# A change to a kernel

A Trainium2 kernel in raw Bass. Each change is traced through the code before it is run; then its result is given, and at the end why.

## The inputs

From the reference program:

~~~python
D_MODEL = 1024
BATCH = 1
SEQ = 256
DEPTH = 2
HEAD_DIM = 64
MIX_HALF = D_MODEL // 2
SGU_GROUPS = 4
SGU_WIDTH = MIX_HALF
SGU_GROUP_DIM = SGU_WIDTH // SGU_GROUPS
CHUNK = 128
DIFF_HEADS = MIX_HALF // (2 * HEAD_DIM)
DIFF_QK = DIFF_HEADS * 2 * HEAD_DIM
DIFF_V = DIFF_HEADS * 2 * HEAD_DIM
Q_BLOCK = 128
DIL_PAIRS = ((128, 1), (512, 4), (2048, 16))
DIL_GROUPS = len(DIL_PAIRS)
DIL_HEADS = MIX_HALF // HEAD_DIM
DIL_WIDTH = DIL_HEADS * HEAD_DIM
WIN_BLOCK = 128
CONV_WIDTH = MIX_HALF
CONV_K = 31
EVEN_IN = 2 * SGU_WIDTH + 2 * DIFF_QK + DIFF_V
ODD_IN = 2 * DIL_GROUPS * DIL_WIDTH + DIL_WIDTH + 2 * CONV_WIDTH
MIX_OUT = SGU_WIDTH + DIFF_V
N_EVEN = (DEPTH + 1) // 2
N_ODD = DEPTH // 2
N_EXPERTS = 16
N_EXPERT_GROUPS = 4
EXPERTS_PER_GROUP = N_EXPERTS // N_EXPERT_GROUPS
TOP_K = 2
EXPERT_FF = D_MODEL // 2
RMS_EPS = 1e-6
LN_EPS = 1e-5
kernel_name = 'hybrid_sgu_diffattn_dilated_conformer_moe'
~~~

The reference program's inputs, by name, type and shape:

~~~text
x: float32 [1, 256, 1024]
c: float32 [1, 1024]
norm1_g: float32 [2, 1024]
norm2_g: float32 [2, 1024]
ada_w: float32 [2, 1024, 6144]
ada_b: float32 [2, 6144]
ev_w_in: float32 [1, 1024, 2560]
ev_w_out: float32 [1, 1024, 1024]
sgu_ln_g: float32 [1, 512]
sgu_ln_b: float32 [1, 512]
sgu_w: float32 [1, 4, 128, 128]
sgu_b: float32 [1, 4, 128]
lam_q1: float32 [1, 64]
lam_k1: float32 [1, 64]
lam_q2: float32 [1, 64]
lam_k2: float32 [1, 64]
diff_subln_g: float32 [1, 128]
od_w_in: float32 [1, 1024, 4608]
od_w_out: float32 [1, 1024, 1024]
conv_w: float32 [1, 31, 512]
conv_b: float32 [1, 512]
conv_ln_g: float32 [1, 512]
conv_ln_b: float32 [1, 512]
router_w: float32 [1024, 16]
router_b: float32 [16]
moe_w_gu: float32 [2, 16, 1024, 1024]
moe_w_down: float32 [2, 16, 512, 1024]
final_g: float32 [1024]
~~~

## The kernel

This version passes the check below. Parts that the changes do not touch are left out, as marked.

~~~python
from contextlib import ExitStack
import concourse.bass as bass
from concourse import mybir
ALU = mybir.AluOpType
ACT = mybir.ActivationFunctionType
AX = mybir.AxisListType.X
F32 = mybir.dt.float32
F32R = mybir.dt.float32r
I32 = mybir.dt.int32
P = 128
D = 1024
KC = D // P
T = 2
PANELS = 7
POS = 16
SLOTS = 64
W = 512
BIG = 1e34
# ... lines 19 to 21 left out
C_C, C_NG, C_ADAB, C_CONVB, C_CLG, C_CLB = 0, 8, 40, 136, 140, 144
C_CONVW = 148
C_SGUB = C_CONVW + 4 * TAPS
C_RW = C_SGUB + 4
C_ALL = C_RW + KC * 16
# ... lines 27 to 34 stand in the diff
FIRST, SECOND = 4, 5
RANKS = [0, 1, 12, 2, 3, 6, 7, 8, 9, 10, 11, 4, 5]
# ... lines 37 to 88 left out
def t_at(l, *use):
    return l * len(T_USES) + T_USES.index(use) + 1
FIRST_ADA = [0, 2, 1, 3]
PRE = [[("ada", 0), ("ada", 2), ("in", "v"), ("in", "q"), ("ada", 1), ("ada", 3), ("ada", 4), ("ada", 5), ("in", "k"),
# ... lines 93 to 99 stand in the diff
BODY_AT = [PRE_AT[0] + len(PRE[0]), PRE_AT[1] + len(PRE[1])]
class Place:
    def __init__(self, at):
        self.slot = at % PANELS
        self.before = at // PANELS
        self.landed = 16 * (self.before + 1)
# ... lines 106 to 113 stand in the diff
class Turn:
# ... lines 115 to 120 left out
NORM_ROOT = [1, 6, 7, 9, 10]
# ... lines 122 to 128 stand in the diff
        h0 = 4 * j if t == 0 else 2 * (j - 2)
        return t, slice(h0, h0 + nh), nh, nk
    h0 = j if t == 0 else 4 * ((j - 2) // 2) + (j - 2) % 2
    return t, slice(h0, h0 + 2 * nh - 1, 2), nh, nk
def heads_of(s):
    return list(range(s.start, s.stop, s.step or 1))
def trunk(nc, x, cols, rows, router_b, ada_w, ev_w_in, ev_w_out, sgu_w, od_w_in, od_w_out, w_gu, w_down,
          final_g, out):
    ctx = ExitStack()
    with ctx:
        def sb(name, shape, dt=F32):
            return ctx.enter_context(nc.sbuf_tensor(name, shape, dt))
        def sem(name):
            return ctx.enter_context(nc.semaphore(name))
# ... lines 143 to 149 left out
        col = sb("col", [P, C_ALL])
# ... lines 151 to 153 left out
        dist = sb("dist", [P, 4, 2 * P])
# ... lines 155 to 157 left out
        HEAD, TAIL = 7168, 5632
# ... lines 159 to 166 left out
        with nc.sbuf_tensor("tail", [P, TAIL], F32) as tail:
            pass
        bank = [ctx.enter_context(nc.psum_tensor(f"bank{b}", [P, 512], F32)) for b in range(8)]
        mixT = xh[:, :, :].rearrange("p t (a n) -> p (t a) n", n=2 * P)
        def panel(s):
            return ring[:, s, :].rearrange("p (c n) -> p c n", c=KC)
        def view(off, *dims, base=scr):
            n = 1
            for d in dims:
                n *= d
            if base is scr and off >= HEAD:
                base, off = tail, off - HEAD
            v = base[:, off:off + n]
            if len(dims) == 2:
                v = v.rearrange("p (a b) -> p a b", a=dims[0])
            if len(dims) == 3:
                v = v.rearrange("p (a b c) -> p a b c", a=dims[0], b=dims[1])
            if len(dims) == 4:
                v = v.rearrange("p (a b c d) -> p a b c d", a=dims[0], b=dims[1], c=dims[2])
            return v
        sm = lambda off, *dims: view(off, *dims, base=small)
# ... lines 188 to 190 left out
        scale = lambda l, s, c: mod[:, l, 24 * s + 8 + c:24 * s + 9 + c]
# ... lines 192 to 197 left out
        nslope = sm(80, 2, 8)
        qscale = sm(96, 4)
        lamrow = sm(100, 8)
        lam_t = sm(108, 4)
        mx = sm(112, 2, 8)
        nm_ev = sm(128, 2, 8)
        den_ev = sm(144, 2, 8)
# ... lines 205 to 212 stand in the diff
        mv = sm(412, 4)
# ... lines 214 to 233 left out
        qT = [view(0, 4, 256), view(1024, 4, 256)]
        kT = [view(2048, 4, 256), view(3072, 4, 256)]
        vv = view(4096, 2, 512)
        idx = view(7168, 256).bitcast(I32)
# ... lines 238 to 245 left out
        acc_odd = [gb[:, 0, 0:W], gb[:, 0, W:2 * W]]
        acc_experts = acc_odd + [gb[:, 1, W:2 * W], view(512, W)]
        ROW_BANK = [bank[b] for b in (4, 5, 7, 4, 4, 5)]
        def acc_of(j):
            return (acc_even if j // 2 % 2 == 0 else acc_odd)[j % 2]
        sg = gb[:, 1, :].rearrange("p (c n) -> p c n", c=4)
        glu = view(5120, 4, 286)
# ... lines 253 to 259 stand in the diff
        pcur = [slots[:, k] for k in range(2)]
        pg = [view(512 * k, 2, 2 * P) for k in range(2)]
        pt = [view(1024 + 512 * k, 2, 2 * P) for k in range(2)]
# ... lines 263 to 288 left out
        panel_done = [sem(f"panel_done{s}") for s in range(PANELS)]
# ... lines 290 to 292 left out
        const_step, consts, dist_i, dist_done, sguw_masked = (sem(n) for n in (
            "const_step", "consts", "dist_i", "dist_done", "sguw_masked"))
# ... lines 295 to 299 left out
        quarter, xh_dve = sem("quarter"), sem("xh_dve")
# ... lines 301 to 306 left out
        turn_full, turn_free = sem("turn_full"), sem("turn_free")
        misc_full, misc_free = sem("misc_full"), sem("misc_free")
        fill_act = [sem("fill_act0"), sem("fill_act1")]
        fill_dve = [sem("fill_dve0"), sem("fill_dve1")]
        score_done, score_out, p_ready, a_ready, lam_part = (sem(n) for n in (
# ... lines 312 to 314 left out
            "vn_ready", "sgu_mixed", "aout_ready", "bout_ready"))
# ... lines 316 to 321 stand in the diff
        ov_in = [sem(f"over_in{l}") for l in range(2)]
# ... lines 323 to 349 left out
        def split(l, b):
            return (BLOCKS - 1) * l + b + 1
        def nth(l, b):
            return BLOCKS * l + b + 1
        FILLS = [[("in", n, h) for n, _ in EV_ORDER for h in range(2)] + [("out", j, t) for j in range(2) for t in range(2)],
                 [("in", n, h) for n, _ in OD_ORDER for h in range(2)] + [("out", j, t) for j in range(2) for t in range(2)]]
        DVE_EMPTIES = [{0, 1}, {"a", 0, 1}]
        def emptied(l, f):
            mine = FILLS[l][f][1] in DVE_EMPTIES[l]
            n = sum((FILLS[l][g][1] in DVE_EMPTIES[l]) == mine for g in range(f + 1))
            return (fill_dve if mine else fill_act)[l], n
        def wait_fill(eng, l, f):
            pl = pre_place(l, FILLS[l][f][:2])
            eng.wait_ge(panel_done[pl.slot], pl.done)
        def fill_bank(f, l=1):
            return bank[f % 4] if l else bank[4 + f] if f < 2 else bank[(f - 2) % 4]
        block = ctx.enter_context(nc.Block())
        @block.sync
        def _(sp):
# ... lines 369 to 372 left out
            def load_pre(l):
                offs = dict(EV_ORDER if l == 0 else OD_ORDER)
                for k, (kind, n) in enumerate(PRE[l]):
# ... lines 376 to 380 left out
                    else:
                        src = out_v[l][:, :, n * W:(n + 1) * W]
                    load(pl, panel(pl.slot), src, PRE_AT[l] + k >= PANELS)
                    if l == 0 and k == 4:
                        sp.dma_start(sgw, sgu_w[0].rearrange("g t s -> t g s")).then_inc(sguw_in, 16)
                    if l == 0 and k == 5:
                        sp.dma_start(row, rows.partition_broadcast(P)).then_inc(rows_in, 16)
                        sp.dma_start(rb_row[:, :], router_b.partition_broadcast(P)).then_inc(rb_in, 16)
            def load_front(l, n, expert):
                src = gu_v[l][1, expert]
                for c in range(4):
                    sp.dma_start(front[n][c], src[:, c * D:(c + 1) * D]).then_inc(front_in[n], 16)
            def load_body(l):
                e = {k: k for k in range(NATURAL)}
                for at, (kind, k) in enumerate(BODY[l]):
# ... lines 396 to 401 stand in the diff
                        load_front(l, 1, 1)
                    if (kind, k) == ("D", NATURAL):
                        sp.wait_ge(front_done, 3 * l + 2)
# ... lines 405 to 409 left out
                    if k not in e:
                        if k == NATURAL:
                            sp.wait_ge(order_ready, l + 1)
# ... lines 413 to 510 left out
        def _(pe):
# ... lines 512 to 519 left out
            def transposes(blocks, which=None, rows_=P):
                which = which or turn
                b = bank[6] if which is turn else bank[7]
                take(which)
                for k, src in enumerate(blocks):
                    ins = pe.transpose(b[:, k * P:(k + 1) * P], src, ident[:, :])
                give(which, ins)
# ... lines 527 to 562 left out
            def ada_sum(acc, pl):
                take(misc)
                pe.wait_ge(panel_done[pl.slot], pl.done)
                ins = column_sums(bank[7], 0, acc, ones[:, 0:1])
                give(misc, ins)
# ... lines 568 to 613 left out
            def gate_rows(l, s, halves=(0, 1)):
                for h in halves:
                    take(misc)
                    for m in range(4):
                        c = 24 * s + 16 + 4 * h + m
                        ins = pe.matmul(bank[7][:, m * P:(m + 1) * P], mod[:, l, c:c + 1].to_broadcast([P, P]),
                                        ident[:, :], start=True, stop=True)
                    give(misc, ins)
            def fill(l, f, part=None):
# ... lines 623 to 639 left out
                for c in range(first_c, first_c + (4 if part is None else 2)):
# ... lines 641 to 649 left out
                    for h in range(2):
# ... lines 651 to 653 left out
                        else:
                            for m in range(2):
                                ins = pe.matmul(banks[h][:, m * 256:(m + 1) * 256],
                                                w[:, c, (2 * h + m) * P:(2 * h + m + 1) * P], x_part[:, c, :],
                                                start=(c == 0 and m == 0), stop=(c == KC - 1), skip_group_check=True)
# ... lines 659 to 665 stand in the diff
                for step in ATT_PE[l]:
                    if step == "F":
# ... lines 668 to 673 left out
                    t, hs, nh, nk = att_fill(l, j)
                    if step[0] == "S" and l == 0:
                        if n >= 2:
                            pe.wait_ge(score_out, n)
# ... lines 678 to 702 left out
                    else:
                        if j in (0, 2):
                            take(misc)
                            if l == 0 and j == 0:
                                pe.wait_ge(*emptied(0, 7))
                        pe.wait_ge(turn_free, at_turn[n])
# ... lines 709 to 712 left out
                        for v, h in enumerate(heads):
                            for kb in range(nb):
                                for o in range(0, P, r):
                                    a = (v * nb + kb) * P + o
                                    ins = pe.matmul(bank[7][o:o + r, h * wd:(h + 1) * wd], p_[n % 2][:, a:a + r],
                                                    vv[:, kb, h * wd:(h + 1) * wd], start=(kb == 0), stop=(kb == nb - 1),
                                                    skip_group_check=True)
                        if j in (1, 5):
                            give(misc, ins)
# ... lines 722 to 727 stand in the diff
                def late_rows(*js):
                    for j in js:
                        row_products(bank[j // 2 % 2], pre_place(0, ("ada", j)))
                def late_sums():
# ... lines 732 to 736 left out
                    pe.wait_ge(panel_done[pl.slot], pl.done)
                    give(misc, column_sums(bank[7], 8, acc_of(10), ones[:, 0:1]))
                def spatial():
                    pe.wait_ge(score_out, 6)
# ... lines 741 to 781 left out
            def odd():
# ... lines 783 to 796 left out
                def conv_squares():
                    take(misc)
                    pe.wait_ge(sq_ready, 1)
                    for t in range(T):
                        for c in range(4):
                            ins = pe.matmul(bank[7][:, t:t + 1], sg[:, c, t * P:(t + 1) * P], ones[:, 0:1],
                                            start=(c == 0), stop=(c == 3))
                    give(misc, ins)
                def conv_rows():
                    take(misc)
# ... lines 807 to 828 stand in the diff
                    ins = pe.matmul(bank[6][g:g + 32, 0:2 * P], col[:, o:o + 32], hT[:, c, :], start=(c < 4), stop=(c >= 4),
                                    skip_group_check=True)
# ... lines 831 to 1065 left out
        def _(act):
            turn = Turn()
            def turn_copy(dst, n):
                act.wait_ge(turn_full, turn.value(1))
                turn.tick()
                act.activation(dst, n, ACT.Copy).then_inc(turn_free, 1)
            def square(ph, k):
                t, j = (k % 2, k // 2) if ph % 2 else (k // 2, k % 2)
                to = view(2048 + W * k, W) if ph % 2 else xh[:, t, j * W:(j + 1) * W]
                of = xs[:, t, j * W:(j + 1) * W] if ph in (0, 1, 3) else bank[4 + k][:, :]
                return act.activation(to, of, ACT.Square, accum_out=ssq4[:, t, j:j + 1])
# ... lines 1077 to 1085 stand in the diff
                for k in (0, 1, 3):
                    act.wait_ge(tail_full, 4 * l + k + 1)
# ... lines 1088 to 1091 left out
            def norm(ph):
                act.wait_ge(pow_done, NORM_ROOT[ph])
                for j in range(2):
                    of = bank[4 + j][:, :] if ph == 2 else xs[:, 0, j * W:(j + 1) * W]
                    act.activation(xh[:, 0, j * W:(j + 1) * W], of, ACT.Copy, scale=rstd[:, 0:1]).then_inc(xh_ready, 1)
# ... lines 1097 to 1107 left out
                if s == 1:
# ... lines 1109 to 1111 left out
                    act.activation(router_sum, bank[6][:, 0:2 * P], ACT.Copy).then_inc(router_out, 1)
# ... lines 1113 to 1115 left out
            def exps(l, n, j, s_, nm, den):
                t, hs, nh, nk = att_fill(l, j)
                act.wait_ge(score_out, n + 1)
                for v, h in enumerate(heads_of(hs)):
                    slope = 2.0 ** (-2 * (h // 2 + 1)) if l == 0 else 2.0 ** -(h + 1)
                    o = s_[n % 2][:, v * nk:(v + 1) * nk]
# ... lines 1122 to 1128 stand in the diff
                    j = int(step[1]) if len(step) > 1 else 0
                    n, t = base + j, att_fill(l, j)[0]
                    if step == "F":
                        if todo:
                            for f in todo.pop(0):
                                f()
                    elif step[0] == "S":
                        if l == 0:
                            exps(l, n, j, s_, nm_ev[:, t, :], den_ev[:, t, :])
                        else:
                            exps(l, n, j, s_, nm_od[:, g, 8 * t:8 * t + 8], den_od[:, g, 8 * t:8 * t + 8])
                    elif step[0] == "T":
                        w = 2 * P if l == 0 else 4 * P
                        turn_copy(p_[n % 2][:, 0:w], bank[6][:, 0:w])
            def even():
# ... lines 1144 to 1173 left out
                def u_out(h):
                    wait_fill(act, 0, 8 + h)
                    act.activation(uu[:, h, :], fill_bank(8 + h, 0)[:, :], ACT.Gelu_apprx_tanh).then_inc(fill_act[0], 1)
# ... lines 1177 to 1182 left out
            def empty_odd(f):
                _, name, h = FILLS[1][f]
                wait_fill(act, 1, f)
                b = fill_bank(f)
                if name == "gate":
# ... lines 1188 to 1221 stand in the diff
                l, a = ROUTE_ROWS[n]
                pl = body_place(l, ("A", a))
                act.wait_ge(panel_done[pl.slot], pl.done)
                act.activation(acc_experts[n % 4], ROW_BANK[n][:, :], ACT.Copy).then_inc(acc_out, 1)
            def route(l):
                act.wait_ge(lgm_ready, l + 1)
                act.activation(pr, lg, ACT.Exp).then_inc(pr_ready, 1)
# ... lines 1229 to 1310 left out
        def _(dve):
            misc = Turn()
            steps = [0]
            def step(ins):
                steps[0] += 1
                ins.then_inc(dve_step, 1)
                dve.wait_ge(dve_step, steps[0])
            def misc_in():
                dve.wait_ge(misc_full, misc.value(1))
                misc.tick()
# ... lines 1321 to 1338 left out
            def ada_out(l, j):
                misc_in()
                ada_add(l, j, bank[7]).then_inc(misc_free, 1)
# ... lines 1342 to 1344 left out
            def gates_out(s, halves=(0, 1)):
                for h in halves:
                    misc_in()
                    dve.tensor_copy(gb[:, s, h * W:(h + 1) * W], bank[7][:, :]).then_inc(misc_free, 1)
            ada = lambda j: ada_acc(acc_of(j), pre_place(0, ("ada", j)))
            def late_ada_out():
                misc_in()
                bias = col[:, C_ADAB:C_ADAB + 96].rearrange("p (l k) -> p l k", l=2)
                dve.tensor_tensor(mod[:, 0, 32:48], bank[7][:, 0:16], bias[:, 0, 32:48], ALU.add).then_inc(misc_free, 1)
            def scale_up(l, s, cs):
                o = C_NG + 8 * (2 * l + s)
                dve.wait_ge(misc_free, misc.n)
# ... lines 1357 to 1359 left out
            def open_phase(ph):
# ... lines 1361 to 1373 stand in the diff
            def tail_rstd(ph):
# ... lines 1375 to 1416 left out
            def scores(l, n, j, s_, nm, d):
# ... lines 1418 to 1433 left out
                dve.tensor_tensor(nm[:, hs], m, nslope[:, l, hs], ALU.mult).then_inc(score_out, 1)
            def at_turn_of(l, n):
# ... lines 1436 to 1441 stand in the diff
                r = rden[:, t, hs]
                step(dve.reciprocal(r, den_ev[:, t, hs]))
# ... lines 1444 to 1451 left out
            def sub_norm(t):
                misc_in()
                dve.tensor_copy(oo, bank[7][:, :]).then_inc(misc_free, 1)
                dve.wait_ge(misc_free, misc.n)
# ... lines 1456 to 1459 left out
            def sub_norm_scale(t):
# ... lines 1461 to 1464 left out
                dve.scalar_tensor_tensor(out=b4, in0=o4, scalar=1.0 - LAM_INIT,
                                         in1=row[:, R_SUBG:R_SUBG + P].unsqueeze(1).to_broadcast([P, 4, P]),
# ... lines 1467 to 1480 stand in the diff
                    o = R_LAM + 128 * k
                    step(dve.tensor_tensor(lam_p[:, k, :], row[:, o:o + 64], row[:, o + 64:o + 128], ALU.mult))
                dve.tensor_reduce(lam_t[:, 0:2], lam_p, AX, ALU.add).then_inc(lam_part, 1)
# ... lines 1484 to 1542 left out
            def odd():
# ... lines 1544 to 1558 left out
                def taps(js):
                    for j in js:
                        for c in range(4):
                            src = glu[:, c, j:j + 256]
                            w = col[:, C_CONVW + c * TAPS + j:C_CONVW + c * TAPS + j + 1]
                            if j == 0:
                                ins = dve.tensor_scalar(conv[:, c, :], src, w, col[:, C_CONVB + c:C_CONVB + c + 1],
                                                        ALU.mult, ALU.add)
                            else:
                                dve.wait_ge(conv_step, n_conv[0] - 3)
                                ins = dve.scalar_tensor_tensor(out=conv[:, c, :], in0=src, scalar=w, in1=conv[:, c, :],
                                                               op0=ALU.mult, op1=ALU.add)
                            n_conv[0] += 1
                            if n_conv[0] < 4 * TAPS:
# ... lines 1573 to 1609 stand in the diff
                       .then_inc(misc_free, 1)
                    dve.wait_ge(misc_free, misc.n)
                    dve.tensor_copy(stat[:, 1:2], mv[:, 0:1]).then_inc(pow_asked, 1)
                    dve.wait_ge(pow_done, 8)
                    for t in range(T):
                        ins = dve.tensor_scalar(sg[:, 0, t * P:(t + 1) * P], ident[:, :], mv[:, 2 + t:3 + t], None, ALU.mult)
                    ins.then_inc(diag_ready, 1)
                def conv_norm():
                    misc_in()
                    dve.tensor_tensor(conv, bank[7][:, 0:256].unsqueeze(1).to_broadcast([P, 4, 256]), conv, ALU.mult)\
# ... lines 1620 to 1652 stand in the diff
                for t in range(T):
                    ins = dve.scalar_tensor_tensor(out=tmp[:, t, :], in0=vals[:, t, :], scalar=one[:, t:t + 1],
# ... lines 1655 to 1768 left out
                def activation(b):
                    dve.wait_ge(sil_ready, nth(l, b))
                    dve.tensor_tensor(act_t[b % 2], bank[b % 2][:, 256:512], sil[b % 2], ALU.mult).then_inc(act_ready, 1)
# ... lines 1772 to 1941 left out
~~~

## The check

Each version is built for the chip and then run in the instruction-level simulator with its race detector on. The run must end, and the outputs must be finite and agree with the reference within bounds. A version can fail by a data race, a semaphore race, a deadlock, NaN or inf, wrong values, a read of memory that it has not written, or a refusal by the build. The simulator fills memory that was never written with NaN and refuses most reads of bytes that still belong to an earlier tile. The race detector takes semaphore waits and drains, with what follows from them, as order. Queue order serves between TensorE's matmuls and transposes, except in the row-tile case below; on another engine it does not order a compute instruction's write after an earlier compute instruction's read, whatever the distance. It also counts as data races, when nothing orders them, two engines on one PSUM bank and 32-partition quadrant, reads included; two matmuls from different row tiles of one tiling mode into one bank and quadrant; and two Pool instructions in which different Q7 cores both read or both write the same 16 partitions, the cores being counted from each operand's start partition. A wait on an engine's compute instruction covers its earlier compute instructions. Most reads of SBUF or PSUM bytes last written under another tensor's name are refused, padding included.

## Change 1, to the kernel above

~~~diff
--- before.py
+++ after.py
@@ -27,8 +27,10 @@
 R_LNG, R_LNB, R_SUBG, R_LAM, R_RB = 0, 512, 1024, 1152, 1408
 R_ALL = R_RB
 EV_ORDER = [("v", 512), ("q", 1024), ("k", 1536), ("vd", 2048), ("u", 0)]
-OD_ORDER = [("gate", 4096), ("a", 3584), ("v", 3072), ("q0", 0), ("k0", 1536), ("q1", 512), ("k1", 2048),
-            ("q2", 1024), ("k2", 2560)]
+OD_ORDER = [("gate", 4096), ("a", 3584), ("v", 3072), ("q1", 512), ("k1", 2048), ("q2", 1024), ("k2", 2560),
+            ("q0", 0), ("k0", 1536)]
+QK_BUFFER = {"1": 0, "2": 1, "0": 0}
+DENSE = 10
 NATURAL = 3
 SORTED = POS - NATURAL
 BLOCK = [(0,), (1,), (2,), (3, 4), (5,), (5,), (6, 7)] + [(k,) for k in range(8, 14)] + [(14, 15)]
@@ -93,7 +95,7 @@
         ("in", "vd"), ("ada", 6), ("ada", 7), ("ada", 8), ("ada", 9), ("in", "u"), ("ada", 10), ("ada", 11),
         ("out", 0), ("out", 1)],
        [("in", "gate"), ("ada", 4), ("in", "a"), ("ada", 5), ("in", "v"), ("ada", 6), ("ada", 7)]
-       + [("in", n) for n, _ in OD_ORDER[3:7]] + [("ada", 8), ("in", "q2"), ("in", "k2"), ("ada", 9),
+       + [("in", n) for n, _ in OD_ORDER[3:7]] + [("ada", 8), ("in", "q0"), ("in", "k0"), ("ada", 9),
                                                ("out", 0), ("out", 1)]]
 BODY = [body_items(True), body_items(False)]
 PRE_AT = [0, len(PRE[0]) + len(BODY[0])]
@@ -106,8 +108,9 @@
         self.done = self.before + 1
 def pre_place(l, item):
     return Place(PRE_AT[l] + PRE[l].index(item))
-FRONT_AT = [5, 3]
-FRONT_FREE = [11, 31]
+FRONT_AT = [5, 5]
+FRONT_FREE = [11, 23]
+MERGED_AT = 3
 FRONT_OF = {0: 0, 1: 1, 3: 1}
 def body_place(l, item):
     return Place(BODY_AT[l] + BODY[l].index(item))
@@ -122,7 +125,8 @@
 ATT_PE = ["S0 F T0 S2 T1 A0 A1 F T2 S4 T3 A2 A3 F T4 T5 A4 A5 F".split(),
           "S0 F T0 S2 T1 A0 A1 F T2 S4 T3 A2 A3 F T4 T5 A4 A5 F".split()]
 ATT_ACT = ["S0 S1 F T0 T1 S2 S3 F T2 T3 S4 S5 F T4 F T5 F".split(),
-           "S0 S1 F T0 T1 S2 S3 F T2 T3 S4 S5 F T4 T5 F".split()]
+           "S0 S1 F T0 T1 S2 S3 T2 T3 S4 S5 F T4 T5".split()]
+QUARTERS = [[0, 1, 2, 3], [0, 2, 1, 3]]
 def att_fill(l, j):
     nh, nk, t = (4, P, 0) if j < 2 else (2, 2 * P, 1)
     if l == 0:
@@ -205,8 +209,9 @@
         rden = sm(160, 2, 8)
         nm_od = sm(176, 3, 16)
         den_od = sm(224, 3, 16)
-        e_od = sm(272, 3, 16)
-        w_od = sm(320, 3, 16)
+        e_class = sm(272, 2, 16)
+        e_token = [sm(304 + 16 * t, 2, 8) for t in range(T)]
+        w_token = [sm(336 + 16 * t, 2, 8) for t in range(T)]
         nmin = sm(368, 16)
         wsum = sm(384, 16)
         stat = sm(400, 12)
@@ -253,7 +258,12 @@
         conv = view(7168, 4, 256)
         sc_o = [view(6272, 512), view(8192, 512)]
         pT_o = [view(8704, 512), view(9216, 512)]
-        og = view(9728, 3, 16, 64)
+        og_class, og_token = view(9728, 2, 528), view(10784, 2, 528)
+        og_second = view(10784, 2, 512)
+        v_class = mixT[:, 0:4, :]
+        class_dist = dist[:, 2, 0:2 * 64].rearrange("p (k n) -> p k n", k=2)
+        nm_class = [og_class[:, :, 512:520], nm_od[:, 1, :].rearrange("p (u h) -> p u h", u=2)]
+        den_class = [og_class[:, :, 520:528], den_od[:, 1, :].rearrange("p (u h) -> p u h", u=2)]
         hT_all = hT[:, :, :].rearrange("p c n -> p (c n)")
         x_hi, x_lo = sb("x_hi", [P, T, D], F32R), sb("x_lo", [P, T, D], F32R)
         slots = sb("slots", [P, 2, T, 4 * SLOTS], F32R)
@@ -316,6 +326,8 @@
         sq_ready, conv_ready, xc_ready, xn_ready, dout_ready, ediff_ready, e_ready, cout_ready = (sem(n) for n in (
             "sq_ready", "conv_ready", "xc_ready", "xn_ready", "dout_ready", "ediff_ready", "e_ready", "cout_ready"))
         conv_step = sem("conv_step")
+        class_full, class_out, v_turned, merged, og_turned, out_half = (sem(n) for n in (
+            "class_full", "class_out", "v_turned", "merged", "og_turned", "out_half"))
         lgm_ready, pr_ready, oh_ready, flag_ready = (sem(n) for n in ("lgm_ready", "pr_ready", "oh_ready", "flag_ready"))
         p_built, sil_ready, act_ready, y_out, tail_full, tail_free = (sem(n) for n in (
             "p_built", "sil_ready", "act_ready", "y_out", "tail_full", "tail_free"))
@@ -396,6 +408,12 @@
                     if at == FRONT_AT[l]:
                         sp.wait_ge(turn_free, FRONT_FREE[l])
                         load_front(l, 0, 0)
+                    if l == 1 and at == MERGED_AT:
+                        sp.wait_ge(merged, 1)
+                        for r in range(4):
+                            for t in range(T):
+                                o = 64 * (r % 2) + 32 * t
+                                sp.dma_start(og_token[r::4, t, :], og_class[o:o + 32, r // 2, :]).then_inc(og_turned, 16)
                     if (kind, k) == ("X", NATURAL):
                         sp.wait_ge(lo_ready, 4 * (l + 1))
                         sp.wait_ge(row_sum, 4 + 2 * l)
@@ -659,7 +677,7 @@
                 if f % 2 == 1 and part != 0:
                     ins.then_inc(panel_done[pl.slot], 1)
             def attention(l, g, between):
-                base = 6 * (g if l == 0 else g + 1)
+                base = DENSE * l
                 q, k = qT[g % 2], kT[g % 2]
                 s_, p_ = (sc, pT) if l == 0 else (sc_o, pT_o)
                 todo = list(between)
@@ -722,6 +740,47 @@
                     if step[0] == "T":
                         at_turn[n] = turn.n
             at_turn = {}
+            def class_scores(x):
+                pe.wait_ge(score_out, 6 + 2 * x)
+                if x:
+                    pe.wait_ge(class_out, x)
+                for v in range(4):
+                    for r in range(4):
+                        o, c = 256 * (r // 2) + 64 * v, 64 * (r % 2)
+                        for m in range(2):
+                            rows_, toks = slice(64 * m, 64 * m + 64), slice(64 * r, 64 * r + 64)
+                            ins = pe.matmul(bank[4 + m][c:c + 64, o:o + 64], qT[x][rows_, v, toks], kT[x][rows_, v, toks],
+                                            start=True, stop=True)
+                            if v == 3 and r == 3:
+                                ins.then_inc(score_done, 1)
+            def class_turns(x):
+                for m in range(2):
+                    n = 6 + 2 * x + m
+                    pe.wait_ge(p_ready, n + 1)
+                    transposes([sc_o[m][:, b * P:(b + 1) * P] for b in range(4)])
+                    at_turn[n] = turn.n
+            def class_values(x):
+                pe.wait_ge(turn_free, at_turn[7 + 2 * x])
+                if x == 0:
+                    pe.wait_ge(v_turned, 256)
+                for m in range(2):
+                    for v in range(2):
+                        for r in range(4):
+                            c, o = 64 * (r % 2), 256 * (r // 2) + P * v
+                            for w in range(2):
+                                half = slice(64 * w, 64 * w + 64)
+                                ins = pe.matmul(bank[4 + w][c:c + 64, o + 64 * m:o + 64 * m + 64],
+                                                pT_o[m][half, o + c:o + c + 64],
+                                                v_class[half, r, P * v + 64 * m:P * v + 64 * m + 64],
+                                                start=True, stop=True)
+                ins.then_inc(class_full, 1)
+            def out_rows(j, t):
+                pl = pre_place(1, ("out", j))
+                w = panel(pl.slot)
+                for c in range(4):
+                    ins = pe.matmul(fill_bank(18 + 2 * j + t)[:, :], mixT[:, c, t * P:(t + 1) * P], w[:, c, :],
+                                    start=False, stop=(c == 3), skip_group_check=True)
+                ins.then_inc(*((panel_done[pl.slot], 1) if t else (out_half, 1)))
             def even():
                 base = 0
                 ada = lambda j: ada_sum(acc_of(j), pre_place(0, ("ada", j)))
@@ -807,22 +866,41 @@
                     pe.wait_ge(diag_ready, 1)
                     ins = pe.matmul(bank[7][:, 0:256], ones[:, :], sg[:, 0, :], start=True, stop=True)
                     give(misc, ins)
-                ada = lambda j: (lambda: ada_sum(acc_odd[j % 2], pre_place(1, ("ada", j))))
-                attention(1, 0, [[F(10)], [F(11)], [F(12)], [F(13)]])
+                ada = lambda j: ada_sum(acc_odd[j % 2], pre_place(1, ("ada", j)))
+                class_scores(0)
+                fill(1, 10)
+                class_turns(0)
+                fill(1, 11)
+                class_values(0)
+                fill(1, 12)
+                fill(1, 13)
                 conv_sums()
                 pe.wait_ge(*emptied(1, 13))
-                attention(1, 1, [[ada(8), F(14, 0), conv_squares, F(14, 1)], [F(15, 0), conv_rows, F(15, 1)], [F(16)],
-                                 [ada(9), F(17)]])
-                gate_rows(1, 0)
+                class_scores(1)
+                ada(8)
+                fill(1, 14, 0)
+                conv_squares()
+                fill(1, 14, 1)
+                class_turns(1)
+                fill(1, 15, 0)
+                conv_rows()
+                fill(1, 15, 1)
+                class_values(1)
+                gate_rows(1, 0, (0,))
+                fill(1, 16)
+                ada(9)
+                fill(1, 17)
+                gate_rows(1, 0, (1,))
                 pe.wait_ge(*emptied(1, 17))
-                attention(1, 2, [[F(18, 0)], [F(18, 1)], [F(20, 0)], [F(20, 1)]])
+                pe.wait_ge(class_out, 2)
+                attention(1, 0, [[F(18, 0)], [F(18, 1)], [F(20, 0)], [F(20, 1)]])
                 for t in range(T):
-                    pe.wait_ge(cout_ready, 1)
-                    transposes([qT[0].rearrange("p a b -> p (a b)")[:, t * 512 + c * P:t * 512 + (c + 1) * P]
+                    pe.wait_ge(cout_ready, t + 1)
+                    transposes([qT[1].rearrange("p a b -> p (a b)")[:, t * 512 + c * P:t * 512 + (c + 1) * P]
                                 for c in range(4)])
-                pe.wait_ge(turn_free, turn.n)
-                fill(1, 19)
-                fill(1, 21)
+                    pe.wait_ge(turn_free, turn.n)
+                    for j in range(2):
+                        out_rows(j, t)
             def route(l):
                 for c in range(KC):
                     g, o = 32 * (c % 4), C_RW + 16 * (c - (c % 4 == 3))
@@ -1077,9 +1155,9 @@
             def squares(ph):
                 if ph == 0:
                     act.wait_ge(x_in, 16)
-                for k in range(4):
+                for n, k in enumerate(QUARTERS[ph // 2] if ph % 2 else range(4)):
                     if ph % 2:
-                        act.wait_ge(quarter, 4 * (ph // 2) + k + 1)
+                        act.wait_ge(quarter, 4 * (ph // 2) + n + 1)
                     ins = square(ph, k)
                 ins.then_inc(ssq_ready, 1)
             def tail_squares(l):
@@ -1122,7 +1200,7 @@
                     ins = act.activation(o, o, ACT.Exp, scale=slope, bias=nm[:, h:h + 1], accum_out=den[:, h:h + 1])
                 ins.then_inc(p_ready, 1)
             def attention(l, g, between):
-                base = 6 * (g if l == 0 else g + 1)
+                base = DENSE * l
                 s_, p_ = (sc, pT) if l == 0 else (sc_o, pT_o)
                 todo = list(between)
                 for step in ATT_ACT[l]:
@@ -1188,34 +1266,66 @@
                     ins = act.activation(sg[:, 2 * h:2 * h + 2, :], b[:, :].rearrange("p (c n) -> p c n", c=2), ACT.Sigmoid)
                 elif name == "v":
                     ins = act.activation(vv[:, h, :], b[:, :], ACT.Copy)
-                elif name[0] == "q":
+                else:
+                    to = (qT if name[0] == "q" else kT)[QK_BUFFER[name[1]]]
                     for m in range(2):
                         c = 2 * h + m
-                        ins = act.activation(qT[int(name[1]) % 2][:, c, :], b[:, m * 256:(m + 1) * 256], ACT.Copy,
-                                             scale=qscale[:, c:c + 1])
-                else:
-                    ins = act.activation(kT[int(name[1]) % 2][:, 2 * h:2 * h + 2, :],
-                                         b[:, :].rearrange("p (c n) -> p c n", c=2), ACT.Copy)
+                        dst, src = to[:, c, :], b[:, m * 256:(m + 1) * 256]
+                        if name[1] != "0":
+                            dst, src = dst.rearrange("p (r a) -> p a r", r=4), src.rearrange("p (a r) -> p a r", r=4)
+                        if name[0] == "q":
+                            ins = act.activation(dst, src, ACT.Copy, scale=qscale[:, c:c + 1])
+                        else:
+                            ins = act.activation(dst, src, ACT.Copy)
                 ins.then_inc(fill_act[1], 1)
+            def values_by_class():
+                act.wait_ge(*emptied(1, 5))
+                for r in range(4):
+                    for t in range(T):
+                        for w in range(2):
+                            o = 64 * w + 32 * t
+                            act.dma_start(v_class[o:o + 32, r, :].rearrange("p (v n) -> p v n", v=2),
+                                          vv[r::4, t, :].rearrange("p (v w n) -> p v w n", v=2, w=2)[:, :, w, :])\
+                               .then_inc(v_turned, 16)
+            def class_exps(x, m):
+                n = 6 + 2 * x + m
+                act.wait_ge(score_out, n + 1)
+                for u in range(2):
+                    for v in range(4):
+                        h, o = 2 * v + m, 256 * u + 64 * v
+                        ins = act.activation(sc_o[m][:, o:o + 64], sc_o[m][:, o:o + 64], ACT.Exp, scale=2.0 ** -(h + 1),
+                                             bias=nm_class[x][:, u, h:h + 1], accum_out=den_class[x][:, u, h:h + 1])
+                ins.then_inc(p_ready, 1)
+            def weights_exp(n, e):
+                act.wait_ge(ediff_ready, n)
+                act.activation(e, e, ACT.Exp).then_inc(e_ready, 1)
             def odd():
-                E = lambda f: (lambda: empty_odd(f))
                 for p in range(5):
                     if p != 1:
                         empty_odd(2 * p)
                         empty_odd(2 * p + 1)
-                attention(1, 0, [[], [E(10), E(11)], [], [E(12), E(13)]])
+                    if p == 2:
+                        values_by_class()
+                for m in range(2):
+                    class_exps(0, m)
+                for m in range(2):
+                    turn_copy(pT_o[m], bank[6][:, :])
+                for f in range(10, 14):
+                    empty_odd(f)
                 act.wait_ge(xc_ready, 1)
                 act.activation(sg, conv, ACT.Square).then_inc(sq_ready, 1)
-                def conv_out():
-                    act.wait_ge(xn_ready, 1)
-                    for c in range(4):
-                        act.activation(mixT[:, 4 + c, :], conv[:, c, :], ACT.Silu, scale=col[:, C_CLG + c:C_CLG + c + 1],
-                                       bias=col[:, C_CLB + c:C_CLB + c + 1]).then_inc(dout_ready, 1)
-                attention(1, 1, [[], [E(14), E(15)], [conv_out], [E(16), E(17)]])
-                def group_exp():
-                    act.wait_ge(ediff_ready, 1)
-                    act.activation(e_od, e_od, ACT.Exp).then_inc(e_ready, 1)
-                attention(1, 2, [[], [], [group_exp]])
+                for m in range(2):
+                    class_exps(1, m)
+                weights_exp(1, e_class)
+                for m in range(2):
+                    turn_copy(pT_o[m], bank[6][:, :])
+                act.wait_ge(xn_ready, 1)
+                for c in range(4):
+                    act.activation(mixT[:, 4 + c, :], conv[:, c, :], ACT.Silu, scale=col[:, C_CLG + c:C_CLG + c + 1],
+                                   bias=col[:, C_CLB + c:C_CLB + c + 1]).then_inc(dout_ready, 1)
+                for f in range(14, 18):
+                    empty_odd(f)
+                attention(1, 0, [[lambda: weights_exp(2, e_token[0])], [lambda: weights_exp(3, e_token[1])]])
                 for t in range(T):
                     mixed_T(0, t)
             def row_out(n):
@@ -1361,13 +1471,15 @@
                 scale_up(ph // 2, ph % 2, range(8)).then_inc(x_ready, 1)
             def distances():
                 rem, away = oo[:, 0:256].bitcast(I32), oo[:, 256:512]
-                for k, d in ((2, 4), (3, 16)):
-                    step(dve.tensor_single_scalar(rem, idx, d - 1, ALU.bitwise_and))
-                    step(dve.tensor_copy(away, rem))
-                    step(dve.tensor_scalar(away, away, 1.0, BIG, ALU.min, ALU.mult))
-                    dve.scalar_tensor_tensor(out=dist[:, k, :], in0=dist[:, 0, :], scalar=1.0 / d, in1=away,
+                step(dve.tensor_single_scalar(rem, idx, 3, ALU.bitwise_and))
+                step(dve.tensor_copy(away, rem))
+                step(dve.tensor_scalar(away, away, 1.0, BIG, ALU.min, ALU.mult))
+                for c in range(2):
+                    r, at = slice(64 * c, 64 * c + 64), slice(P + 64 * c, P + 64 * c + 64)
+                    dve.tensor_copy(class_dist[r, 0, :], dist[r, 0, at])
+                    dve.scalar_tensor_tensor(out=class_dist[r, 1, :], in0=dist[r, 0, at], scalar=0.25, in1=away[r, at],
                                              op0=ALU.mult, op1=ALU.add).then_inc(dist_done, 1)
-                    dve.wait_ge(dist_done, k - 1)
+                    dve.wait_ge(dist_done, c + 1)
             def tail_stats(l):
                 dve.wait_ge(tail_full, 4 * l + 3)
                 dve.bn_stats(stat[:, 0:6], bank[6][:, :]).then_inc(tail_free, 1)
@@ -1436,6 +1548,67 @@
                 if l == 0:
                     return 1 + n + 1
                 return 1 + 6 + 4 + (n - 6) + 1
+            def class_scores(x):
+                for m in range(2):
+                    n = 6 + 2 * x + m
+                    dve.wait_ge(score_done, n + 1)
+                    if n >= 8:
+                        dve.wait_ge(turn_full, at_turn_of(1, n - 2))
+                    o = sc_o[m].rearrange("p (h k) -> p h k", h=8)
+                    step(dve.tensor_tensor(o, bank[4 + m][:, :].rearrange("p (h k) -> p h k", h=8),
+                                           class_dist[:, x:x + 1, :].to_broadcast([P, 8, 64]), ALU.subtract))
+                    step(dve.tensor_reduce(mx[:, m, :], o, AX, ALU.max))
+                    dve.tensor_tensor(nm_class[x][:, :, m::2], mx[:, m, :].rearrange("p (u v) -> p u v", u=2),
+                                      nslope[:, 1, m::2].unsqueeze(1).to_broadcast([P, 2, 4]), ALU.mult).then_inc(score_out, 1)
+            def class_values(x):
+                dve.wait_ge(class_full, x + 1)
+                to = (og_class[:, :, 0:512] if x == 0 else og_second).rearrange("p u (v w n) -> p u v w n", v=2, w=2)
+                for w in range(2):
+                    ins = dve.tensor_copy(to[:, :, :, w, :], bank[4 + w][:, :].rearrange("p (u v n) -> p u v n", u=2, v=2))
+                ins.then_inc(class_out, 1)
+                dve.wait_ge(class_out, x + 1)
+            def class_maxima():
+                least = nmin.rearrange("p (u h) -> p u h", u=2)
+                dve.wait_ge(score_out, DENSE)
+                step(dve.tensor_tensor(least, nm_class[0], nm_class[1], ALU.min))
+                e = e_class.rearrange("p g (u h) -> p g u h", u=2)
+                dve.tensor_tensor(e[:, 1], least, nm_class[1], ALU.subtract)
+                dve.tensor_tensor(e[:, 0], least, nm_class[0], ALU.subtract).then_inc(ediff_ready, 1)
+            def class_merge():
+                e = e_class.rearrange("p g (u h) -> p g u h", u=2)
+                of = [og_class[:, :, 0:512].rearrange("p u (h n) -> p u h n", h=8),
+                      og_second.rearrange("p u (h n) -> p u h n", h=8)]
+                dve.wait_ge(e_ready, 1)
+                dve.tensor_copy(nm_class[0], nmin.rearrange("p (u h) -> p u h", u=2))
+                for x in range(2):
+                    step(dve.tensor_tensor(den_class[x], den_class[x], e[:, x], ALU.mult))
+                dve.tensor_tensor(den_class[0], den_class[0], den_class[1], ALU.add)
+                for x in range(2):
+                    step(dve.tensor_tensor(of[x], of[x], e[:, x].unsqueeze(3).to_broadcast([P, 2, 8, 64]), ALU.mult))
+                dve.tensor_tensor(og_class[:, :, 0:512], og_class[:, :, 0:512], og_second, ALU.add).then_inc(merged, 1)
+            def token_weights(t):
+                e, w, hs = e_token[t], w_token[t], slice(8 * t, 8 * t + 8)
+                of = og_token[:, t, 0:512].rearrange("p (h n) -> p h n", h=8)
+                if t == 0:
+                    dve.wait_ge(og_turned, 128)
+                dve.wait_ge(score_out, DENSE + 2 + 4 * t)
+                step(dve.tensor_tensor(nmin[:, hs], nm_od[:, 0, hs], og_token[:, t, 512:520], ALU.min))
+                dve.tensor_tensor(e[:, 0, :], nmin[:, hs], nm_od[:, 0, hs], ALU.subtract)
+                dve.tensor_tensor(e[:, 1, :], nmin[:, hs], og_token[:, t, 512:520], ALU.subtract).then_inc(ediff_ready, 1)
+                dve.wait_ge(e_ready, 2 + t)
+                dve.tensor_tensor(w[:, 0, :], e[:, 0, :], den_od[:, 0, hs], ALU.mult)
+                step(dve.tensor_tensor(w[:, 1, :], e[:, 1, :], og_token[:, t, 520:528], ALU.mult))
+                step(dve.tensor_tensor(wsum[:, hs], w[:, 0, :], w[:, 1, :], ALU.add))
+                step(dve.reciprocal(wsum[:, hs], wsum[:, hs]))
+                step(dve.tensor_tensor(e, e, wsum[:, hs].unsqueeze(1).to_broadcast([P, 2, 8]), ALU.mult))
+                step(dve.tensor_tensor(of, of, e[:, 1, :].unsqueeze(2).to_broadcast([P, 8, 64]), ALU.mult))
+            def token_out(t):
+                to = qT[1].rearrange("p a b -> p (a b)")[:, t * 512:(t + 1) * 512]
+                misc_in()
+                dve.tensor_tensor(to.rearrange("p (h n) -> p h n", h=8), bank[7][:, :].rearrange("p (h n) -> p h n", h=8),
+                                  e_token[t][:, 0, :].unsqueeze(2).to_broadcast([P, 8, 64]), ALU.mult).then_inc(misc_free, 1)
+                dve.wait_ge(misc_free, misc.n)
+                dve.tensor_tensor(to, to, og_token[:, t, 0:512], ALU.add).then_inc(cout_ready, 1)
             def combine(n, j):
                 t, hs, nh, nk = att_fill(0, j)
                 dve.wait_ge(p_ready, n + 1)
@@ -1467,14 +1640,17 @@
                                          op0=ALU.mult, op1=ALU.mult).then_inc(bout_ready, 1)
             def residual(l, f, k):
                 j, t = k // 2, k % 2
-                wait_fill(dve, l, f + k)
-                tmp = view(8192 + 512 * (k % 2), 512)
+                if l == 1 and t == 0:
+                    dve.wait_ge(out_half, j + 1)
+                else:
+                    wait_fill(dve, l, f + k)
+                tmp = view((9728 if l else 8192) + 512 * (k % 2), 512)
                 sem_, n = emptied(l, f + k)
                 dve.tensor_tensor(tmp, fill_bank(f + k, l)[:, :], gb[:, 0, j * W:(j + 1) * W], ALU.mult).then_inc(sem_, 1)
                 dve.wait_ge(sem_, n)
                 xx = xs[:, t, j * W:(j + 1) * W]
                 dve.tensor_tensor(xx, xx, tmp, ALU.add).then_inc(quarter, 1)
-                dve.wait_ge(quarter, 4 * l + k + 1)
+                dve.wait_ge(quarter, 4 * l + QUARTERS[l].index(k) + 1)
             def even():
                 dve.wait_ge(rows_in, 16)
                 for k in range(2):
@@ -1573,37 +1749,21 @@
                                 ins.then_inc(conv_step, 1)
                             else:
                                 ins.then_inc(conv_ready, 1)
-                def group(g, between):
-                    for j in range(6):
-                        t = att_fill(1, j)[0]
-                        scores(1, 6 + 6 * g + j, j, sc_o, nm_od[:, g, 8 * t:8 * t + 8], 1 + g)
-                        if j == 1:
-                            between[0]()
-                        if j == 5:
-                            between[2]()
-                        if j in (3, 5):
-                            tt = 0 if j == 3 else 1
-                            misc_in()
-                            dve.tensor_copy(og[:, g, 8 * tt:8 * tt + 8, :],
-                                            bank[7][:, :].rearrange("p (h n) -> p h n", h=8)).then_inc(misc_free, 1)
-                        if j == 3:
-                            between[1]()
-                    between[3]()
                 def ada_odd(j):
                     ada_acc(acc_odd[j % 2], pre_place(1, ("ada", j)))
-                nothing = lambda: None
                 ada_out(1, 6)
                 taps(range(11))
                 ada_out(1, 7)
                 taps(range(11, 22))
-                group(0, [lambda: taps(range(22, 25)), lambda: taps(range(25, 28)), lambda: taps(range(28, 31)),
-                          lambda: ada_odd(8)])
+                class_scores(0)
+                taps(range(22, 31))
+                class_values(0)
+                ada_odd(8)
                 misc_in()
                 dve.scalar_tensor_tensor(out=conv, in0=bank[7][:, 0:256].unsqueeze(1).to_broadcast([P, 4, 256]),
                                          scalar=-1.0 / 512, in1=conv, op0=ALU.mult, op1=ALU.add).then_inc(misc_free, 1)
                 dve.wait_ge(misc_free, misc.n)
                 dve.tensor_copy(stat[:, 0:1], conv[:, 0, 0:1]).then_inc(xc_ready, 1)
-                ada_out(1, 8)
                 def conv_rms():
                     misc_in()
                     dve.tensor_scalar(mv[:, 0:2], bank[7][:, 0:2], 1.0 / 512, LN_EPS, ALU.mult, ALU.add)\
@@ -1620,33 +1780,32 @@
                        .then_inc(misc_free, 1)
                     dve.wait_ge(misc_free, misc.n)
                     dve.tensor_copy(stat[:, 2:3], conv[:, 0, 0:1]).then_inc(xn_ready, 1)
-                    ada_odd(9)
-                group(1, [conv_rms, conv_norm, nothing, lambda: ada_out(1, 9)])
-                gates_out(0)
-                cc = qT[0].rearrange("p a b -> p (a b)").rearrange("p (h n) -> p h n", h=16)
-                def weighted(g):
-                    step(dve.tensor_tensor(og[:, g], og[:, g], w_od[:, g, :].unsqueeze(2).to_broadcast([P, 16, 64]), ALU.mult))
-                def group_weights():
-                    step(dve.tensor_tensor(nmin, nm_od[:, 0, :], nm_od[:, 1, :], ALU.min))
-                    step(dve.tensor_tensor(nmin, nmin, nm_od[:, 2, :], ALU.min))
-                    dve.tensor_tensor(e_od, nmin.unsqueeze(1).to_broadcast([P, 3, 16]), nm_od, ALU.subtract)\
-                       .then_inc(ediff_ready, 1)
-                    dve.wait_ge(e_ready, 1)
-                    step(dve.tensor_tensor(w_od, e_od, den_od, ALU.mult))
-                    step(dve.tensor_tensor(wsum, w_od[:, 0, :], w_od[:, 1, :], ALU.add))
-                    step(dve.tensor_tensor(wsum, wsum, w_od[:, 2, :], ALU.add))
-                    step(dve.reciprocal(wsum, wsum))
-                    step(dve.tensor_tensor(w_od, e_od, wsum.unsqueeze(1).to_broadcast([P, 3, 16]), ALU.mult))
-                    dve.wait_ge(misc_free, misc.n)
-                    weighted(0)
-                    weighted(1)
-                    step(dve.tensor_tensor(cc, og[:, 0], og[:, 1], ALU.add))
-                group(2, [nothing, nothing, group_weights, nothing])
-                dve.wait_ge(misc_free, misc.n)
-                weighted(2)
-                dve.tensor_tensor(cc, cc, og[:, 2], ALU.add).then_inc(cout_ready, 1)
+                class_scores(1)
+                ada_out(1, 8)
+                class_maxima()
+                ada_odd(9)
+                conv_rms()
+                conv_norm()
+                class_values(1)
+                gates_out(0, (0,))
+                class_merge()
+                ada_out(1, 9)
+                gates_out(0, (1,))
+                def dense_scores(j):
+                    t = att_fill(1, j)[0]
+                    scores(1, DENSE + j, j, sc_o, nm_od[:, 0, 8 * t:8 * t + 8], 1)
+                dense_scores(0)
+                dense_scores(1)
+                token_weights(0)
+                dense_scores(2)
+                dense_scores(3)
+                token_out(0)
+                dense_scores(4)
+                dense_scores(5)
+                token_weights(1)
+                token_out(1)
                 dve.wait_ge(xs_back, 4)
-                for k in range(4):
+                for k in QUARTERS[1]:
                     residual(1, 18, k)
             def first_place(vals, width, one, tmp):
                 step(dve.tensor_reduce(one, vals, AX, ALU.max))
~~~

### Trace

1. The hunks in order.
- OD_ORDER puts q1,k1,q2,k2 before q0,k0; QK_BUFFER and DENSE=10 are new. PRE[1] follows.
- FRONT_AT, FRONT_FREE and MERGED_AT change. ATT_ACT[1] loses one F. QUARTERS[1] is [0,2,1,3].
- `small` is re-carved into e_class, e_token and w_token. The old og becomes og_class/og_token/og_second; v_class lies in mixT and class_dist in dist.
- New semaphores: class_full, class_out, v_turned, merged, og_turned, out_half.
- SP gains eight regrouping DMAs. PE gains class_scores, class_turns, class_values and out_rows, on banks 4, 5, 6 and 0 to 3.
- PE odd() is reordered. ACT squares follow QUARTERS, q/k are stored by class, and ACT issues the v DMAs.
- DVE distances are rebuilt, the class and token merges are added, and residual and its loop use QUARTERS.

2. Fill numbering. FILLS[1] is now gate 0,1; a 2,3; v 4,5; q1 6,7; k1 8,9; q2 10,11; k2 12,13; q0 14,15; k0 16,17; out 18 to 21. Class 0 therefore needs fills up to 9, class 1 up to 13 and dense up to 17. PE prints waits on `emptied(1, 13)` and `emptied(1, 17)`; the wait before class_scores(0) is in a left-out part. Is qT[0] overwritten by fill 14 while class_scores(0) reads it? The ACT empty first takes wait_fill, whose panel_done comes from the later PE fill 15, so the reads are covered.

3. Row tiles in one bank. class_scores reads rows 64*m and writes `bank[4 + m]`; class_values reads half w and writes `bank[4 + w]`. Row tile 0 stays in bank 4 and row tile 1 in bank 5. Each matmul has start and stop set on its own columns, so clearing of bits over the bank, which the Trainium skill's PSUM page describes, spoils no partial sum.

4. Order on banks 4 and 5. class_values(0) waits for `at_turn[7]`; those turn copies follow ACT's exps, which follow DVE's score_out. class_scores(1) then takes `score_out` at 8 and `class_out` at 1, and class_out sits on the second DVE copy. Both banks have been read by then.

5. Head mapping. Class scores place h=2v+m at column 256u+64v. After the transpose, block b=2u+v' has partition half w, with v=2v'+w, hence h=4v'+2w+m. v_class holds vv column 256v'+128w+64m, the same head. The DVE copy to `(v w n)` restores that order.

6. DMA counts. v uses 4*2*2=16 DMAs, and 16*16=256 equals `v_turned` 256. The og move uses 8 DMAs, giving 128 for `og_turned`. vv is covered by ACT's wait on `emptied(1, 5)`. og_token overwrites og_second only after `merged`, which rides on the last DVE read of og_second.

7. Space. In tail, og_class is 2560..3616 and og_token 3616..4672, inside 5632. residual's tmp at 9728 covers 2560..3584, over og_class; the og_class DMA reads ended before `og_turned` 128, which DVE awaited.

8. misc order. PE: conv_sums, ada 8, squares, rows, gate half 0, ada 9, gate half 1, attention values. DVE: the mean subtraction, ada_out 8, conv_rms, conv_norm, gate half 0, ada_out 9, gate half 1, token_out. They match. gate half 0 writes acc_odd[0], last read by ada(8), which was awaited; gate half 1 writes acc_odd[1] after ada_out 9.

9. Is there a cycle around weights_exp(1)? ACT waits for ediff_ready 1 before its second class turn copies. DVE reaches class_maxima after ada_out(1, 8). PE issues ada(8) right after class_scores(1), before class_turns(1). No cycle there. Token weights 0 need DENSE+2 scores, which precede them on DVE, and ACT's first F comes after S0 S1.

10. Turn count. The formula in at_turn_of gives turn 12 for n=6, so n=6..15 take 12..21 and the two final transposes 22 and 23. That agrees with FRONT_FREE[1]=23.

11. out_rows. For t=0 it runs j=0, then j=1, each incrementing out_half; for t=1 each increments panel_done. residual(1,18,k) in order 0,2,1,3 waits out_half 1, out_half 2, then the two panels. Banks are 2, 0, 3, 1, so PE's writes for t=1 miss the banks DVE reads for t=0. The quarter values are 5,6,7,8 through `QUARTERS[l].index(k) + 1`, and ACT's n+1 agrees.

12. residual has another counted wait: `sem_, n = emptied(l, f + k)`, `.then_inc(sem_, 1)`, `dve.wait_ge(sem_, n)`. Was n adapted to the new order? `emptied` counts matching entries in `range(f + 1)`, that is in FILLS order. For l=1, `DVE_EMPTIES` is `{"a", 0, 1}`, so DVE's entries are fills 2,3,18,19,20,21 with n = 1,2,3,4,5,6.

13. Running it. The two a fills bring fill_dve[1] to 2, one each as `emptied` counts them; their code is left out. residual k=0 (f=18) makes it 3 and waits for 3: it passes. The second trip is k=2 (f=20): its multiply raises the semaphore to 4, then DVE waits for n=5. The missing increment belongs to k=1 (f=19), which DVE itself would issue only after this wait.

14. Could another engine supply it? The printed ACT empties of layer 1 use fill_act[1] and skip p=1, the a fills. Out fills are emptied only by DVE's residual. With the old order 0,1,2,3 the values were 3,4,5,6, matching n each time. The diff touches neither `emptied` nor FILLS' out order.

15. Consequence. DVE stops in residual k=2, so quarter stays at 5. ACT's squares(3) needs quarter 6 for its second piece and stops. The MoE of layer 1 never starts.

16. Weighing. The traced class paths closed on their waits; nothing printed fails before the residual. The wait for 5 with 4 available is met on every schedule. The forecast is a hang in layer 1's output residual, with DVE waiting on an increment that is its own later one.

Verdict before the run: it deadlocks (chance of passing: 4 in 100).

### Result

The version deadlocked.

~~~text
DeadlockException: Deadlock detected!
simulate(): machine quiescent with 17 timeline(s) still parked — deadlock:
  Core 0: DVE waits for an instruction of its own.
  The program has branches, so an instruction said to be still to come may never run.
  Core 0: DVE is stuck at I-6998 (TensorTensor, kernel.py:1652): fill_dve1 (Sem161) is 4 and must be >= 5. DVE I-7001 (Te
~~~

## Trying a fix

Steps 12 to 14 hold: at kernel.py:1652 DVE waits for `fill_dve1` 5 with 4 posted, because `emptied` ranks fill 20 behind fill 19. I-7001 is named where the message is cut. The repair makes `emptied` itself follow QUARTERS, so every caller's count matches the new order.

~~~diff
--- before.py
+++ after.py
@@ -369,4 +369,7 @@
         def emptied(l, f):
             mine = FILLS[l][f][1] in DVE_EMPTIES[l]
+            first = len(FILLS[l]) - 4
+            if f >= first:
+                f = first + QUARTERS[l].index(f - first)
             n = sum((FILLS[l][g][1] in DVE_EMPTIES[l]) == mine for g in range(f + 1))
             return (fill_dve if mine else fill_act)[l], n
~~~

Layer 1's out fills 18, 20, 19, 21 now yield counts 3, 4, 5, 6, in the order in which residual posts them. Layer 0 keeps its order and its counts, and no fill before the last four changes. The remaining risk lies behind the old stop: squares(3) and the layer 1 body were never reached, and a left-out wait on quarter may assume the old order. A pass is somewhat likelier than a second fault. Chance of passing: 66 in 100.

The patched version passed the check.

The run confirms that layer 1's output residuals now end and that everything behind them passes; the patched version was not run on a chip. The patch cures the fault and gives up nothing of the change. The forecast's "squares(3) and the layer 1 body were never reached" is too wide: residual k=0 had already raised `quarter` to 5, which lets squares(3) do its first piece. SP had also entered `load_body(1)`: it issues there the DMAs that raise `og_turned` to 128, and DVE awaits that count in token_weights(0), before the residuals.

## Why change 1 failed

The rule comes from the code: DVE itself raises `fill_dve1` in residual, and then waits for the multiply that raised it. That wait's target must be the number of increments posted up to and including that multiply, in the order in which DVE issues them. A higher target waits for an instruction behind the wait, and a lower one does not cover the multiply. The old loop `for k in range(4)` visited the out fills in FILLS order and so protected the count. A chip would hang too (not run): the Trainium skill's page on debugging hangs lists unsatisfiable semaphore waits as a cause.

The trace in hindsight. The trace's forecast was right. Steps 12 and 13 decided it. The patched version passed, so the check found no second fault behind the stop.

Step 1 is false in "ATT_ACT[1] loses one F": the old string has four F and the new has two, so two are lost.

Step 3 is false in "on its own columns": r=0 and r=1 use the same columns, on partitions starting at 0 and 64; r=2 and r=3 likewise.

Step 2's wait before class_scores(0) and step 13's a-fill increments rest on left-out lines; the reported value 4 agrees with two a-fill increments plus two residual multiplies.

To carry over. When a change reorders a loop whose semaphore targets are computed from a fixed list, recount in the new order every wait on a semaphore that the loop raises, inside the loop and on other engines; here `quarter` was adapted and `emptied` was not.
